# A change to a kernel

A Trainium2 kernel in Tile for eight cores. Each change is traced through the code before it is run; then its result is given, and at the end why.

## The inputs

From the reference program:

~~~python
D_MODEL = 2048
BATCH = 1
SEQ = 256
DEPTH = 1
RMS_EPS = 1e-6
ATTN_HEADS = 16
ATTN_HEAD_DIM = 128
Q_LORA = 512
KV_LORA = 256
IDX_HEADS = 16
IDX_DIM = 64
INDEX_TOPK = 256
Q_BLOCK = 128
SSM_EXPAND = 2
SSM_INNER = SSM_EXPAND * D_MODEL
SSM_HEAD_DIM = 64
SSM_HEADS = SSM_INNER // SSM_HEAD_DIM
SSM_GROUPS = 8
SSM_HEADS_PER_GROUP = SSM_HEADS // SSM_GROUPS
SSM_STATE = 128
SSM_CONV = 4
SSM_CONV_DIM = SSM_INNER + 2 * SSM_GROUPS * SSM_STATE
SSM_CHUNK = 256
PEER_HEADS = 8
PEER_NKEYS = 128
PEER_EXPERTS = PEER_NKEYS * PEER_NKEYS
PEER_KEY_DIM = 128
PEER_TOPK = 16
PEER_BLOCK = 128
IN_WIDTHS = (Q_LORA, KV_LORA, IDX_DIM, IDX_HEADS, SSM_INNER, SSM_CONV_DIM, SSM_HEADS, D_MODEL, D_MODEL)
IN_WIDTH = sum(IN_WIDTHS)
IN_OFFSETS = tuple(int(o) for o in np.cumsum(IN_WIDTHS)[:-1])
kernel_name = "hybrid_dsa_mamba2_peer_block"
~~~

The reference program's inputs, by name, type and shape, before any split over the cores:

~~~text
x: bfloat16 [1, 256, 2048]
g_norm1: bfloat16 [1, 2048]
w_in: bfloat16 [1, 2048, 15248]
g_cq: bfloat16 [1, 512]
g_ckv: bfloat16 [1, 256]
w_uq: bfloat16 [1, 512, 2048]
w_ukv: bfloat16 [1, 256, 4096]
g_qn: bfloat16 [1, 128]
g_kn: bfloat16 [1, 128]
w_iq: bfloat16 [1, 512, 1024]
w_o_attn: bfloat16 [1, 2048, 2048]
conv_w: bfloat16 [1, 4, 6144]
conv_b: bfloat16 [1, 6144]
dt_bias: bfloat16 [1, 64]
a_log: bfloat16 [1, 64]
d_skip: bfloat16 [1, 64]
g_ssm: bfloat16 [1, 4096]
w_o_ssm: bfloat16 [1, 4096, 2048]
w_out: bfloat16 [1, 2048, 2048]
g_norm2: bfloat16 [1, 2048]
w_peer_q: bfloat16 [1, 2048, 2048]
peer_keys: bfloat16 [1, 8, 2, 128, 128]
peer_u: bfloat16 [1, 16384, 2048]
peer_v: bfloat16 [1, 16384, 2048]
~~~

## The kernel

This version passes the check below. Parts that the changes do not touch are left out, as marked.

~~~python
import ml_dtypes
import numpy as np
from concourse import bass, mybir
BF = mybir.dt.bfloat16
F32 = mybir.dt.float32
U32 = mybir.dt.uint32
ALU = mybir.AluOpType
ACT = mybir.ActivationFunctionType
AX = mybir.AxisListType
G8 = [list(range(8))]
EIGHT = ("core_a", "core_b", "hbm")
EPS = 1e-6
NEG = -1.0e30
SENT = -3.0e38
KB = 1024
def input_shard_spec():
    col = (None, None, EIGHT)
    row = (None, EIGHT)
    return {
        "w_uq": col, "w_ukv": col, "w_o_attn": col, "w_o_ssm": col, "w_out": col, "w_peer_q": col,
        "peer_keys": (None, EIGHT, None, None, None),
        "peer_u": (None, EIGHT, None), "peer_v": (None, EIGHT, None),
        "dt_bias": row, "a_log": row, "d_skip": row, "g_ssm": row, "g_norm2": row,
    }
def _tables():
# ... lines 26 to 29 left out
        for tt in range(2):
# ... lines 31 to 39 left out
    fold = np.tile(np.eye(32, dtype=np.float32), (4, 1))
    hm = np.repeat(np.eye(4, dtype=np.float32), 32, axis=0)
    iota = np.tile(np.arange(128, dtype=np.float32), (128, 1))
    const = np.concatenate([fold, hm, iota], axis=1)
    tri = np.where(np.arange(128)[:, None] > np.arange(128)[None, :], NEG, 0.0).astype(np.float32)
    fold8 = np.tile(np.eye(16, dtype=np.float32), (8, 1))
# ... lines 46 to 51 left out
def kernel(tc, ins, outs):
    nc = tc.nc
    V, S, P, T, SY = nc.vector, nc.scalar, nc.gpsimd, nc.tensor, nc.sync
# ... lines 55 to 59 left out
    with tc.manual_schedule(engines={mybir.EngineType.PE, mybir.EngineType.DVE, mybir.EngineType.Activation, mybir.EngineType.Pool}), tc.sbuf_pool(name="small", bufs=1) as sm, tc.sbuf_pool(name="arena", bufs=1) as ar, \
            tc.psum_pool(name="pa", bufs=3) as ppa, tc.psum_pool(name="pf", bufs=5) as ppf:
        def at(shape, dtype, off, name, bufs=1):
            return ar.tile(shape, dtype, name=name, offset=off, bufs=bufs)
        def pa(shape, dtype=F32):
            return ppa.tile(shape, dtype, name="pa", tag="pa")
        def pf(shape, dtype=F32):
            return ppf.tile(shape, dtype, name="pf", tag="pf")
        def allgather(pairs, pattern="R p f -> S p R f", stream=None):
            with tc.collective(replica_groups=G8, shared_outs=[d for d, _ in pairs], sems=1, stream=stream) as cc:
                n = 0
                for d, s in pairs:
                    n += cc.remote_dma_broadcast_einops(d, s, remote_sem=cc.sems[0], repeat=pattern)
                cc.wait_inc(cc.sems[0], n, acquire=[d for d, _ in pairs])
                return cc.last_trigger
        class Region:
            def __init__(self, lo, hi):
                self.cur, self.hi = lo, hi
            def __call__(self, shape, dtype, name, bufs=1):
                n = int(np.prod(shape[1:])) * (4 if dtype in (F32, U32) else 2)
                o = self.cur
                self.cur = o + (n + 31) // 32 * 32 * bufs
                assert self.cur <= self.hi, (name, self.cur, self.hi)
                return at(shape, dtype, o, name, bufs)
        SYNC = mybir.DependencyInfo(mybir.DependencyClass.Sync, mybir.DependencyReason.DATA)
        ORDER = mybir.DependencyInfo(mybir.DependencyClass.NoSync, mybir.DependencyReason.DATA)
        chain = []
        def ld(out, in_, depth=3, behind=None):
            i = SY.dma_start(out=out, in_=in_).ins
            if behind is not None:
                tc.add_manual_dep(i, behind.ins.name, SYNC, reason="behind a send")
            if chain:
                tc.add_manual_dep(i, chain[-1].name, ORDER, reason="load order")
            if len(chain) >= depth:
                tc.add_manual_dep(i, chain[-depth].name, SYNC, reason="load depth")
            chain.append(i)
            return i
        RA = Region(0, 64 * KB)
        RM = Region(152 * KB, 184 * KB)
        WG0 = RA.cur
        RA.cur += 18 * KB
        WG = Region(WG0, WG0 + 18 * KB)
# ... lines 102 to 106 left out
        constb = sm.tile([128, constb_np.shape[1]], BF, name="constb")
        S.dma_start(out=constb[:, 0:256], in_=constb_d[:, 0:256])
# ... lines 109 to 115 left out
        for tt in range(2):
            ld(xt[tt][:], x_d[0, tt * 128:(tt + 1) * 128, :])
        vecs = sm.tile([52, 128], BF, name="vecs")
        S.dma_start(out=vecs[0:16, :], in_=ins["g_norm1"][0, :].rearrange("(k p) -> k p", p=128))
# ... lines 120 to 122 left out
        onesb = sm.tile([128, 1], BF, name="onesb")
        V.memset(onesb[:], 1.0)
        warm = sm.tile([128, 1], BF, name="warm")
        S.activation(warm[:], onesb[:], ACT.Exp)
        mhalf = sm.tile([128, 8], F32, name="mhalf")
        V.memset(mhalf[:], -0.5)
        def wslice(off, per, n):
            return w_in[0, :, bass.ds(pid * per + off, n)].rearrange("(k p) c -> p k c", p=128)
        const = sm.tile([128, const_np.shape[1]], F32, name="const")
# ... lines 132 to 134 left out
        ident = sm.tile([128, 128], F32, name="ident")
        V.tensor_copy(ident[:], identb)
        ident = ident[:]
        ones = sm.tile([128, 128], F32, name="ones")
# ... lines 139 to 149 left out
        g2b = sm.tile([128, 2], BF, name="g2b")
        P.dma_start(out=vecs[46:50, :], in_=ins["g_cq"][0, :].rearrange("(c p) -> c p", p=128))
        P.dma_start(out=vecs[50:52, :], in_=ins["g_ckv"][0, :].rearrange("(c p) -> c p", p=128))
        e1_block = tc.collective(replica_groups=G8, shared_outs=[call[tt][:].rearrange("p (r c) -> p r c", r=8) for tt in range(2)], sems=1)
        e1 = e1_block.__enter__()
        wdt = sm.tile([128, 16, 8], BF, name="wdt")
        hv = sm.tile([8, 2], BF, name="hv")
# ... lines 157 to 176 left out
        percore = sm.tile([128, per_core_np.shape[2]], F32, name="percore")
        pcd = per_core_d[bass.ds(pid, 1), :, :].rearrange("a p f -> (a p) f")
        ld(wdt[:], wslice(11088, 8, 8), depth=4)
        def ldwiq(q, behind=None):
            ld(wiq[:, 2 * q:2 * q + 2, :], ins["w_iq"][0, 256 * q:256 * q + 256, :].rearrange("(k p) c -> p k c", p=128), depth=4, behind=behind)
# ... lines 182 to 190 left out
        ssq = sm.tile([128, 2], F32, name="ssq")
        xb = [[pf([128, 8, 128], BF) for _ in range(2)] for _ in range(2)]
        for tt in range(2):
            for k in range(16):
                T.transpose(xb[tt][k // 8][:, k % 8, :], xt[tt][:, k * 128:(k + 1) * 128], identb)
            if tt == 0:
                T.transpose(gps[:], vecs[0:16, :], identb[0:16, 0:16])
                g1T = sm.tile([128, 16], F32, name="g1T")
# ... lines 199 to 202 left out
        def gmul(k):
            g = g1T[:, k].unsqueeze(2).to_broadcast([128, 8, 106])
            V.tensor_tensor(wgh[:, k], wc[:, k], g, ALU.mult)
            P.tensor_tensor(wgf[:, k], wc[:, k], g, ALU.mult)
        def hts(lo, hi):
            for k in range(lo, hi):
                V.tensor_scalar(hT[:, k, :], xT[:, k, :], g1T[:, k:k + 1], None, ALU.mult)
# ... lines 210 to 218 left out
        vps = pf([128, 52], BF)
        for i, (w, k0) in enumerate(((wgh, 0), (wgh, 8), (wgl, 0), (wgl, 8))):
            for tt in range(2):
                for k in range(k0, k0 + 8):
                    T.matmul(lat[tt][:], lhsT=xT[:, k, tt * 128:(tt + 1) * 128], rhs=w[:, k, :], start=(i == 0 and k == 0), stop=(i == 3 and k == 15))
        ms = sm.tile([128, 2], F32, name="ms")
        V.tensor_scalar(ms[:], ssq[:], 1.0 / 2048, EPS, ALU.mult, ALU.add)
        rst = sm.tile([128, 2], F32, name="rst")
        P.tensor_tensor(rst[:], ms[:], mhalf[:, 0:2], ALU.pow)
        vT = sm.tile([128, 52], F32, name="vT")
        def ccol(i, j):
            return 36 + j if i == 4 else 41 + j if i == 5 else (16 + 4 * j + i if j < 4 else 32 + i)
        def cdiags(*ii, eng=None):
            for i in ii:
                for j in range(4):
                    if eng is None:
                        S.activation(cdiag[:, i, j, :], identb, ACT.Copy, scale=vT[:, ccol(i, j):ccol(i, j) + 1])
                    else:
                        eng.tensor_scalar(cdiag[:, i, j, :], identb, vT[:, ccol(i, j):ccol(i, j) + 1], None, ALU.mult)
        hts(0, 4)
        def htsa(lo, hi):
            for k in range(lo, hi):
                S.activation(hT[:, k, :], xT[:, k, :], ACT.Copy, scale=g1T[:, k:k + 1])
        htsa(11, 13)
        def bcast_diag(col2, eng=None):
            diag = sm.tile([128, 2, 128], F32, name="diag")
            for tt in range(2):
                if eng is None:
                    V.tensor_scalar(diag[:, tt, :], ident, col2[:, tt:tt + 1], None, ALU.mult)
                else:
                    eng.activation(diag[:, tt, :], ident, ACT.Copy, scale=col2[:, tt:tt + 1])
            return diag
        def bcast_mm(diag):
            b = pa([128, 256])
            for tt in range(2):
                T.matmul(b[:, tt * 128:(tt + 1) * 128], lhsT=ones, rhs=diag[:, tt, :], start=True, stop=True)
            return b
        for tt in range(2):
            gate_e1 = V.tensor_scalar(cm[tt][:], lat[tt][:], rst[:, tt:tt + 1], None, ALU.mult)
        call8 = [call[tt][:].rearrange("p (r c) -> p r c", r=8) for tt in range(2)]
        e1.wait_inc(e1.sems[0], sum(e1.remote_dma_broadcast_einops(call8[tt], cm[tt][:], remote_sem=e1.sems[0], repeat="R p f -> S p R f") for tt in range(2)), acquire=call8)
        e1_block.__exit__(None, None, None)
        dg = bcast_diag(rst, S)
# ... lines 262 to 301 left out
        def uload(j, behind=None):
            un[j] = at([128, 4, 512], BF, int(nat[j] * KB), f"un{j}")
            for g in range(4):
                ld(un[j][32 * g:32 * g + 32], ins["peer_u"][0, j * 128:(j + 1) * 128, 512 * g:512 * g + 512].rearrange("(m k) d -> k m d", k=32),
                   depth=8, behind=behind)
        def utrans(*jj):
            for j in jj:
                uT[j] = at([128, 8, 128, 2], BF, int((nat[j - 1] if j else 28) * KB), f"uT{j}")
                src = un[j][:].rearrange("p m d -> p (m d)").bitcast(U32).rearrange("p (m h b i) -> p m b h i", m=4, h=2, b=8)
                dst = uT[j][:].rearrange("p b e z -> p (b e z)").bitcast(U32).rearrange("p (b m k) -> p m b k", b=8, m=4)
                for m in range(4):
                    V.transpose(dst[:, m], src[:, m])
# ... lines 314 to 316 left out
        for q in range(2):
            ld(woa[:, 8 * q:8 * q + 8, :], ins["w_o_attn"][0, 1024 * q:1024 * q + 1024, :].rearrange("(k p) c -> p k c", p=128), depth=8 if q == 0 else 5)
        def proj(i, lo=0, hi=16, b=None):
            if b is None:
                b = pf([128, 256])
            for k in range(lo, hi):
                lw = wbc[i - 4][:, k, :] if i >= 4 else wxs[i // 2][:, k, (i % 2) * 128:(i % 2 + 1) * 128]
                T.matmul(b[:], lhsT=lw, rhs=hT[:, k, :], start=(k == 0), stop=(k == 15))
            return b
        def cin(i, b):
            V.tensor_tensor(cins[i][:, 3:259], b[:], rstb[:], ALU.mult)
        def conv(i):
            c = pf([128, 256])
            for j in range(4):
                T.matmul(c[:], lhsT=cdiag[:, i, j, :], rhs=cins[i][:, j:j + 256], start=(j == 0), stop=(j == 3))
            return c
        def silu(i, c):
            cc = ccol(i, 4)
            S.activation(bct[:, i - 4, :] if i >= 4 else xsT[:, i, :], c[:], ACT.Silu, bias=vT[:, cc:cc + 1])
        def table(func):
            S.activation(warm[:], onesb[:], func)
        def cqscale(cc, hi=True, lo=True):
            d, g, b = (cqT, gqc, cqp[cc // 2][:, cc % 2, :]) if cc < 4 else (ckT, gkc, ckp[:, cc - 4, :])
            c = cc % 4
            if hi:
                S.activation(d[0][:, c, :], b, ACT.Copy, scale=g[:, c:c + 1])
            if lo:
                V.scalar_tensor_tensor(d[1][:, c, :], b, g[:, c:c + 1], d[0][:, c, :], ALU.mult, ALU.subtract)
        def ctrans(c0):
            b = (pf if c0 < 512 else pa)([128, 2, 256])
            for c in range(2):
                for tt in range(2):
                    T.transpose(b[:, c, tt * 128:(tt + 1) * 128], call[tt][:, c0 + c * 128:c0 + (c + 1) * 128], ident)
            return b
        p0 = proj(0)
        rbp = bcast_mm(dg)
        rstb = sm.tile([128, 256], F32, name="rstb")
# ... lines 354 to 356 left out
        dtk = sm.tile([128, 2, 8], F32, name="dtk")
        for tt in range(2):
            for k in range(16):
                T.matmul(dtp[:, tt, :], lhsT=hT[:, k, tt * 128:(tt + 1) * 128], rhs=wdt[:, k, :], start=(k == 0), stop=(k == 15))
        for tt in range(2):
            V.tensor_scalar(dtk[:, tt, :], dtp[:, tt, :], rst[:, tt:tt + 1], None, ALU.mult)
        cdiags(0, eng=V)
        ssc = sm.tile([128, 2, 2], F32, name="ssc")
        cj = RA([128, 512], BF, "cj")
        rsc = sm.tile([128, 2], F32, name="rsc")
        epsr = sm.tile([128, 2, 4], F32, name="epsr")
        WG = Region(WG0, WG0 + 18 * KB)
# ... lines 369 to 375 left out
        for tt in range(2):
# ... lines 377 to 385 left out
        for tt in range(2):
            T.transpose(kxp[:, tt * 128:(tt + 1) * 128], kx2[tt][:].rearrange("p a c -> p (a c)"), ident)
        dtt = pf([8, 256])
        for tt in range(2):
            T.transpose(dtt[:, tt * 128:(tt + 1) * 128], dtk[:, tt, :], ident)
        wb = pa([128, 16])
        for tt in range(2):
            T.matmul(wb[:], lhsT=selx[:, tt, :], rhs=call[tt][:, 832:848], start=(tt == 0), stop=(tt == 1))
        hvf = sm.tile([8, 4], F32, name="hvf")
# ... lines 395 to 400 left out
        wm = sm.tile([128, 2, 2, 4], F32, name="wm")
        w4 = sm.tile([128, 4], F32, name="w4")
        for z in range(2):
            V.tensor_tensor(wm[:, z], wb[:].rearrange("p (g a z) -> p z g a", g=2, a=4)[:, z], hm.unsqueeze(1).to_broadcast([128, 2, 4]), ALU.mult)
        V.tensor_reduce(w4[:], wm[:].rearrange("p z g a -> p (z g) a"), AX.X, ALU.add)
        qb = pa([128, 8, 32])
        for h in range(8):
# ... lines 408 to 418 left out
        S.activation(dcm[:, 2, :], dcm[:, 2, :], ACT.Exp, scale=-1.0)
        P.tensor_scalar(dcm[:, 3, :], dcm[:, 1, :], hvf[:, 0:1], 0.0, ALU.add, ALU.max)
        nat[6], nat[7] = wuqo, RA.cur / KB
        rls = [RA([128, 256], F32, f"rl{i}") for i in range(2)] + [at([128, 256], F32, (128 + i) * KB, f"rl{2 + i}") for i in range(2)]
        def ilogits(i):
            z, g = i // 2, i % 2
            b = pa([128, 256])
            for n, (a, kk) in enumerate(((0, 0), (1, 0), (0, 1))):
                T.matmul(b[:], lhsT=qiT[a][64 * z:64 * z + 64, 4 * g:4 * g + 4, :].rearrange("p h q -> p (h q)"), rhs=kxT[kk][64 * z:64 * z + 64, :], start=(n == 0), stop=(n == 2))
            V.tensor_scalar(rls[i][:], b[:], 0.0, w4[:, i:i + 1], ALU.max, ALU.mult)
# ... lines 429 to 437 left out
        c1 = conv(1)
        P.tensor_tensor(rls[0][:], rls[0][:], rls[1][:], ALU.add)
        V.tensor_tensor(rls[2][:], rls[2][:], rls[3][:], ALU.add)
        V.tensor_tensor(rls[0][:], rls[0][:], rls[2][:], ALU.add)
        S.activation(dcm[:, 2, :], dcm[:, 2, :], ACT.Ln, bias=1.0)
        table(ACT.Silu)
# ... lines 444 to 451 left out
        m8 = sm.tile([32, 8], F32, name="m8")
        V.scalar_tensor_tensor(work[:], nonc, NEG, scp[:], ALU.mult, ALU.add)
        proj(2, 8, 16, p2)
        P.tensor_tensor(dcm[:, 0, :], dcm[:, 2, :], dcm[:, 3, :], ALU.add)
        P.tensor_scalar(dcm[:, 2, :], dcm[:, 0, :], hvf[:, 2:3], -1.0, ALU.mult, ALU.mult)
        def topk():
            for _ in range(8):
                V.max(m8[:], work[:])
                yield
                V.match_replace(work[:], m8[:], work[:], SENT)
                yield
        tk = topk()
        def step(n=1):
            for _ in range(n):
                next(tk, None)
# ... lines 467 to 472 left out
        step(1)
        V.tensor_tensor_scan(dcm[:, 1, :], dcm[:, 4, :], dcm[:, 2, :], 0.0, ALU.mult, ALU.add)
        V.tensor_copy(dch[0:8, :], dcm[:, 1, :])
        P.tensor_tensor(dcm[:, 2, :], dcm[:, 1, :], dch[0:8, :], ALU.subtract)
# ... lines 477 to 495 left out
        for tt in range(2):
            for w in range(2):
                T.transpose(dps[:, tt, w, :], dcm[:, w, tt * 128:(tt + 1) * 128], ident[0:8, 0:8])
        dct = sm.tile([128, 2, 2, 8], F32, name="dct")
# ... lines 500 to 503 left out
        for tt in range(2):
# ... lines 505 to 508 left out
        for tt in range(2):
# ... lines 510 to 515 left out
        mall = sm.tile([128, 2, 256], BF, name="mall")
        allgather([(mall[:, tt, :], m01[16 * tt:16 * tt + 16, :]) for tt in range(2)], "R p f -> S (R p) f")
        V.tensor_scalar(rsc[:], ssc[:, 1], EPS, None, ALU.add)
        P.tensor_tensor(rsc[:], rsc[:], mhalf[:, 0:2], ALU.pow)
        for w in range(2):
            V.tensor_scalar(epsr[:, :, 2 * w:2 * w + 2], ssc[:, w].unsqueeze(2).to_broadcast([128, 2, 2]), EPS, EPS * EPS, ALU.mult, ALU.add)
        c0b = sm.tile([128, 8], F32, name="c0b")
        dif = at([128, 2, 8, 128], F32, 128 * KB, "dif")
# ... lines 524 to 537 left out
        cbp = pf([128, 3, 128])
        for i, (s, t) in enumerate(((0, 0), (1, 1), (0, 1))):
            T.matmul(cbp[:, i, :], lhsT=bct[:, 0, s * 128:(s + 1) * 128], rhs=bct[:, 1, t * 128:(t + 1) * 128], start=True, stop=True)
        cbs = RM([128, 3, 128], BF, "cbs")
        S.copy(cbs[:], cbp[:])
        ex = sm.tile([128, 2, 8], F32, name="ex")
# ... lines 544 to 546 left out
        gq = sm.tile([128, 128], F32, name="gq")
        V.tensor_scalar(gq[:], rv["g_qn"], 128.0 ** -0.5, None, ALU.mult)
        V.tensor_tensor(ex[:, 0, :], ex[:, 0, :], dct[:, 0, 0, :], ALU.mult)
        ss8 = sm.tile([128, 2, 4], F32, name="ss8")
# ... lines 551 to 553 left out
        rs8 = sm.tile([128, 2, 4], F32, name="rs8")
# ... lines 555 to 569 left out
        def qkss(tt, qp, kp):
            for j in range(2):
                S.activation(cj[:, 0:128], qp[:, j, :], ACT.Square, accum_out=ss8[:, tt, j:j + 1], scale=128.0 ** -0.5)
            for j in range(2):
                S.activation(cj[:, 0:128], kp[:, j, 0, :], ACT.Square, accum_out=ss8[:, tt, 2 + j:3 + j], scale=128.0 ** -0.5)
            S.activation(vv[:, tt], kp[:, :, 1, :], ACT.Copy, scale=rsc[:, tt:tt + 1])
            V.tensor_tensor(rs8[:, tt, :], ss8[:, tt, :], epsr[:, tt, :], ALU.add)
            P.tensor_tensor(rs8[:, tt, :], rs8[:, tt, :], mhalf[:, 0:4], ALU.pow)
        def qknorm(tt, qp, kp):
            for j in range(2):
                V.scalar_tensor_tensor(qkn[tt][:, j, :], qp[:, j, :], rs8[:, tt, j:j + 1], gq[:], ALU.mult, ALU.mult)
            for j in range(2):
                V.scalar_tensor_tensor(qkn[tt][:, 2 + j, :], kp[:, j, 0, :], rs8[:, tt, 2 + j:3 + j], rv["g_kn"], ALU.mult, ALU.mult)
# ... lines 583 to 593 left out
        def zproj(tt, lo=0, hi=16, zp=None):
            if zp is None:
                zp = pf([128, 512])
            for k in range(lo, hi):
                T.matmul(zp[:], lhsT=hT[:, k, tt * 128:(tt + 1) * 128], rhs=wz[k // 8][:, k % 8, :], start=(k == 0), stop=(k == 15))
            return zp
        def zgate(tt, zp):
            S.activation(z2[tt][:], zp[:], ACT.Silu, scale=rst[:, tt:tt + 1])
        thg = at([128, 4, 256], F32, 60 * KB, "thg")
        def gate(i, lo=0, hi=16, b=None):
            if b is None:
                b = pf([128, 256])
            for k in range(lo, hi):
                T.matmul(b[:], lhsT=wg[i // 2][:, k, (i % 2) * 128:(i % 2 + 1) * 128], rhs=hT[:, k, :], start=(k == 0), stop=(k == 15))
            return b
        def gtanh(i, b):
            V.tensor_tensor(thg[:, i, :], b[:], rstb[:], ALU.mult)
            S.activation(thg[:, i, :], thg[:, i, :], ACT.Tanh, scale=0.5)
        qkT = [RA([128, 4, 256], BF, f"qkT{i}") for i in range(2)]
        assert RA.cur <= 60 * KB, RA.cur / KB
        def qkt(w):
            b = pa([128, 2, 256])
            for j in range(2):
                for tt in range(2):
                    T.transpose(b[:, j, tt * 128:(tt + 1) * 128], qkn[tt][:, 2 * w + j, :], ident)
            S.copy(qkT[0][:, 2 * w:2 * w + 2, :], b[:])
            V.tensor_tensor(qkT[1][:, 2 * w:2 * w + 2, :], b[:], qkT[0][:, 2 * w:2 * w + 2, :], ALU.subtract)
        ssy = sm.tile([128, 2], F32, name="ssy")
        RZ = Region(128 * KB, 136 * KB)
        y2 = [RZ([128, 512], F32, f"y2_{tt}") for tt in range(2)]
        yj = RZ([128, 512], F32, "yj")
        msy = sm.tile([128, 2], F32, name="msy")
        rsy = sm.tile([128, 2], F32, name="rsy")
        RY = Region(cdiag0, cdiag0 + 6 * KB)
        ysT = [RY([128, 4, 128], BF, f"ysT{tt}") for tt in range(2)]
        yns = [RY([128, 512], BF, f"yn{tt}") for tt in range(2)]
        def yout(tt):
            yp = pf([128, 512])
            for h in range(8):
                T.matmul(yp[:, h * 64:(h + 1) * 64], lhsT=wd[tt][:, h, :], rhs=xdt[tt][:, h, :], start=(h == 0), stop=False)
            T.matmul(yp[:], lhsT=identb, rhs=xd[tt][:].rearrange("p h e -> p (h e)"), start=False, stop=True)
            return yp
        def ysq(tt):
            S.activation(yj[:], y2[tt][:], ACT.Square, accum_out=ssy[:, tt:tt + 1])
        def ypow(tt):
            V.tensor_scalar(msy[:, tt:tt + 1], ssy[:, tt:tt + 1], 1.0 / 512, EPS, ALU.mult, ALU.add)
            P.tensor_tensor(rsy[:, tt:tt + 1], msy[:, tt:tt + 1], mhalf[:, 0:1], ALU.pow)
        def ynorm(tt):
            V.scalar_tensor_tensor(yns[tt][:], y2[tt][:], rsy[:, tt:tt + 1], rv["g_ssm"], ALU.mult, ALU.mult)
        def ytrans(tt):
            b = pf([128, 4, 128], BF)
            for c in range(4):
                T.transpose(b[:, c, :], yns[tt][:, c * 128:(c + 1) * 128], identb)
            return S.copy(ysT[tt][:], b[:])
        atT = sm.tile([128, 2, 256], BF, name="atT")
        lg = [at([128, 2, 256], F32, qkn0 + tt * 2 * KB, f"lg{tt}") for tt in range(2)]
        pb = [at([128, 2, 256], BF, WG0 + (10 + tt) * KB, f"pb{tt}") for tt in range(2)]
        mx = [sm.tile([128, 3, 2], F32, name=f"mx{tt}") for tt in range(2)]
        def attout(tt):
            pT = at([128, 2, 2, 128], BF, WG0 + (8 + tt) * KB, f"pT{tt}")
            tb = pa([128, 2, 2, 128], BF)
            for j in range(2):
                for st in range(tt + 1):
                    T.transpose(tb[:, j, st, :], pb[tt][:, j, st * 128:(st + 1) * 128], identb)
            S.copy(pT[:, :, 0:tt + 1, :], tb[:, :, 0:tt + 1, :])
            return pT
        def attout2(tt, pT):
            ob = pa([128, 2, 128])
            for j in range(2):
                for st in range(tt + 1):
                    T.matmul(ob[:, j, :], lhsT=vv[:, st, j, :], rhs=pT[:, j, st, :], start=(st == 0), stop=(st == tt))
            return S.copy(atT[:, :, tt * 128:(tt + 1) * 128], ob[:])
        zp0 = zproj(0)
        qkss(1, *qk1)
        utrans(0)
        xtok = [RM([128, 8, 64], BF, f"xtok{st}") for st in range(2)]
        xdt = [at([128, 8, 64], BF, (140 + st) * KB, f"xdt{st}") for st in range(3)]
# ... lines 671 to 681 left out
        keys = sm.tile([128, 2, 128], BF, name="keys")
# ... lines 683 to 686 left out
        sall = at([128, 8, 2, 4, 128], BF, 12 * KB, "sall")
        with tc.collective(replica_groups=G8, shared_outs=[aall[:], sall[:, :, 0], sall[:, :, 1]], sems=3, stream="m") as cc:
            def e3a():
                n = cc.remote_dma_broadcast_einops(aall[:], atT[:].rearrange("p j t -> p (j t)"), remote_sem=cc.sems[2], repeat="R p f -> S p R f")
                cc.wait_inc(cc.sems[2], n, acquire=[aall[:]])
            def e3(tt):
                n = cc.remote_dma_broadcast_einops(sall[:, :, tt].rearrange("p r c t -> p r (c t)"), ysT[tt][:].rearrange("p c t -> p (c t)"),
                                                   remote_sem=cc.sems[tt], repeat="R p f -> S p R f")
                cc.wait_inc(cc.sems[tt], n, acquire=[sall[:, :, tt]])
            table(ACT.Silu)
            zgate(0, zp0)
# ... lines 698 to 704 left out
            for tt in range(2):
                sl = 128 * (tt + 1)
                b = pa([128, 2, 256])
                for j in range(2):
                    for n, (a, kk) in enumerate(((0, 0), (1, 0), (0, 1))):
                        T.matmul(b[:, j, 0:sl], lhsT=qkT[a][:, j, tt * 128:(tt + 1) * 128], rhs=qkT[kk][:, 2 + j, 0:sl], start=(n == 0), stop=(n == 2))
                lgb.append(b)
            for tt in range(2):
                sl = 128 * (tt + 1)
                V.scalar_tensor_tensor(lg[tt][:, :, 0:sl], mall[:, tt:tt + 1, 0:sl].to_broadcast([128, 2, sl]), NEG, lgb[tt][:, :, 0:sl], ALU.mult, ALU.add)
                V.tensor_reduce(mx[tt][:, 0, :], lg[tt][:, :, 0:sl], AX.X, ALU.max, negate=True)
                for j in range(2):
                    S.activation(lg[tt][:, j, 0:sl], lg[tt][:, j, 0:sl], ACT.Exp, bias=mx[tt][:, 0, j:j + 1], accum_out=mx[tt][:, 1, j:j + 1])
            def probs(tt):
                sl = 128 * (tt + 1)
                V.reciprocal(mx[tt][:, 2, :], mx[tt][:, 1, :])
                for j in range(2):
                    V.tensor_scalar(pb[tt][:, j, 0:sl], lg[tt][:, j, 0:sl], mx[tt][:, 2, j:j + 1], None, ALU.mult)
# ... lines 723 to 735 left out
            ypow(0)
            V.tensor_tensor(yof, yof, yp1[:], ALU.add)
            ynorm(0)
            V.tensor_tensor(y2[1][:], z2[1][:], yof, ALU.mult)
# ... lines 740 to 754 left out
        gtanh(2, g2_)
        utrans(1)
        g3 = gate(3)
        gtanh(3, g3)
        utrans(2)
        xTown = sm.tile([128, 2, 2, 128], BF, name="xTown")
        xps = pf([128, 2, 2, 128], BF)
        for tt in range(2):
# ... lines 763 to 767 left out
        for q in range(2):
            ld(wout[:, 8 * q:8 * q + 8, :], ins["w_out"][0, 1024 * q:1024 * q + 1024, :].rearrange("(k p) c -> p k c", p=128), depth=8, behind=gate_e3 if q == 0 else None)
        wpq = at([128, 16, 256], BF, 168 * KB, "wpq")
        wpqv = ins["w_peer_q"][0].rearrange("(r b i z) c -> r i b (z c)", r=8, b=8, i=16)
        uload(5)
        uload(6)
        def ldwpq(r, behind=None):
            ld(wpq[16 * r:16 * r + 16].rearrange("p (b z) c -> p b (z c)", z=2), wpqv[r], depth=8, behind=behind)
        for r in range(4):
            ldwpq(r)
        RX = Region(8 * KB, 12 * KB)
        RS = Region(84 * KB, 86 * KB)
# ... lines 780 to 782 left out
        def oattn(tt):
            b = pf([128, 2, 128])
            for mc in range(2):
                for k in range(16):
                    T.matmul(b[:, mc, :], lhsT=woa[:, k, mc * 128:(mc + 1) * 128], rhs=aall[:, k // 2, (k % 2) * 256 + 128 * tt:(k % 2) * 256 + 128 * tt + 128], start=(k == 0), stop=(k == 15))
            tg = thg[:, 0:2, halves[tt]]
            V.scalar_tensor_tensor(tg, tg, 1.0, b[:], ALU.add, ALU.mult)
        def ossm(tt):
            last = []
            for mc in range(2):
                b = pf([128, 128])
                for k in range(32):
                    T.matmul(b[:], lhsT=wos[:, k, mc * 128:(mc + 1) * 128], rhs=sall[:, k // 4, tt, k % 4, :], start=(k == 0), stop=(k == 31))
                tg = thg[:, 2 + mc, halves[tt]]
                V.scalar_tensor_tensor(tg, tg, 1.0, b[:], ALU.add, ALU.mult)
                last.append(V.tensor_tensor(mix[tt][:, mc], thg[:, mc, halves[tt]], tg, ALU.add))
            return last[1]
        mix = [RX([128, 2, 128], BF, f"mix{tt}") for tt in range(2)]
        x1T = [sm.tile([128, 2, 128], F32, name=f"x1T{tt}") for tt in range(2)]
# ... lines 802 to 805 left out
        g2 = sm.tile([128, 2], F32, name="g2")
        V.tensor_copy(g2[:], g2b[:])
        iob = sm.tile([128, 128, 2], BF, name="iob")
        V.tensor_copy(iob[:], iota.unsqueeze(2).to_broadcast([128, 128, 2]))
        def wo(tt):
            for z in range(2):
                b = pf([128, 128])
                for n in range(16):
                    k = 2 * (n % 8) + n // 8
                    T.matmul(b[:], lhsT=wout[:, k, :].rearrange("p (c z) -> p z c", z=2)[:, z, :], rhs=mxall[tt][:, k // 2, k % 2, :], start=(n == 0), stop=(n == 15))
                V.scalar_tensor_tensor(x1T[tt][:, z], b[:], 0.5, xTown[:, tt, z], ALU.mult, ALU.add)
                last = V.tensor_scalar(x1g[tt][:, z], x1T[tt][:, z], g2[:, z:z + 1], None, ALU.mult)
            S.activation(sq[tt][:], x1T[tt][:], ACT.Square)
            return last
        def wosum(tt):
            rb = pa([1, 128])
            for z in range(2):
                T.matmul(rb[:], lhsT=onesb[:], rhs=sq[tt][:, z, :], start=(z == 0), stop=(z == 1))
            S.copy(srow[tt][:], rb[:])
        with tc.collective(replica_groups=G8, shared_outs=[t[:, :, m] for t in mxall for m in range(2)], sems=4, stream="x") as cc:
            def e4(tt):
                n = [cc.remote_dma_broadcast_einops(mxall[tt][:, :, m], mix[tt][:, m], remote_sem=cc.sems[2 * tt + m], repeat="R p f -> S p R f") for m in range(2)]
                for m in range(2):
                    cc.wait_inc(cc.sems[2 * tt + m], n[m], acquire=[mxall[tt][:, :, m]])
            oattn(0)
            utrans(3, 4)
            gate_e4 = ossm(0)
            e4(0)
            oattn(1)
            utrans(5)
            gate_e4 = ossm(1)
            for r in range(4, 8):
                ldwpq(r, behind=gate_e4)
            utrans(6)
            e4(1)
        RQ = Region(20 * KB, 28 * KB)
        qTt = [RQ([128, 2, 256], BF, f"qTt{i}") for i in range(2)]
        ms2 = sm.tile([128, 2], F32, name="ms2")
        rst2 = sm.tile([128, 2], F32, name="rst2")
        scs = [RQ([128, 2, 128], F32, f"sc{tt}") for tt in range(2)]
        def qproj(tt):
            b = pa([128, 2, 128])
            for c in range(2):
                for k in range(16):
                    kk = 2 * (k % 8) + k // 8
                    T.matmul(b[:, c, :], lhsT=wpq[:, kk, c * 128:(c + 1) * 128], rhs=xall[:, tt, k % 8, k // 8, :], start=(k == 0), stop=(k == 15))
            for c in range(2):
                S.copy(qTt[0][:, c, halves[tt]], b[:, c, :])
                V.tensor_tensor(qTt[1][:, c, halves[tt]], b[:, c, :], qTt[0][:, c, halves[tt]], ALU.subtract)
        def rms2(tt):
            rp = pa([128, 1])
            T.matmul(rp[:], lhsT=s8[tt][:], rhs=ones[0:8, 0:1], start=True, stop=True)
            V.tensor_scalar(ms2[:, tt:tt + 1], rp[:], 1.0 / 2048, EPS, ALU.mult, ALU.add)
            P.tensor_tensor(rst2[:, tt:tt + 1], ms2[:, tt:tt + 1], mhalf[:, 0:1], ALU.pow)
        def scores(tt):
            b = pa([128, 2, 128])
            for c in range(2):
                for i in range(2):
                    T.matmul(b[:, c, :], lhsT=qTt[i][:, c, halves[tt]], rhs=keysT[:, c, :], start=(i == 0), stop=(i == 1))
            S.activation(scs[tt][:], b[:], ACT.Copy, scale=rst2[:, tt:tt + 1])
        with tc.collective(replica_groups=G8, shared_outs=[xall[:, tt, :, z] for tt in range(2) for z in range(2)] + [t[:] for t in s8], sems=6, stream="y") as cc:
            def e5(tt):
                n = [cc.remote_dma_broadcast_einops(xall[:, tt, :, z], x1g[tt][:, z], remote_sem=cc.sems[2 * tt + z], repeat="R (b i) f -> S (R i) b f", sizes=dict(i=16)) for z in range(2)]
                for z in range(2):
                    cc.wait_inc(cc.sems[2 * tt + z], n[z], acquire=[xall[:, tt, :, z]])
            def s2(tt):
                n = cc.remote_dma_broadcast_einops(s8[tt][:], srow[tt][:], remote_sem=cc.sems[4 + tt], repeat="R p f -> S (R p) f")
                cc.wait_inc(cc.sems[4 + tt], n, acquire=[s8[tt][:]])
            gate_e5 = wo(0)
            e5(0)
            uload(7, behind=gate_e5)
            kb = pf([128, 2, 128], BF)
            for c in range(2):
                T.transpose(kb[:, c, :], keys[:, c, :], identb)
            keysT = sm.tile([128, 2, 128], BF, name="keysT")
            S.copy(keysT[:], kb[:])
            gate_e5 = wo(1)
            e5(1)
            wosum(0)
            s2(0)
            qproj(0)
            wosum(1)
            s2(1)
            for j in range(8, 16):
                uload(j, behind=gate_e5)
        vnat = [None] * 16
        vslot = [52, 56, 80, 64, 68, 72, 76, 0, 4, 60, 8, 32, 36, 40, 44, 48]
        def vload(j):
            vnat[j] = at([128, 2048], BF, vslot[j] * KB, f"vn{j}")
            ld(vnat[j][:], ins["peer_v"][0, j * 128:(j + 1) * 128, :], depth=8 if j < 2 else 3)
        acts = [at([128, 4, 256], BF, (12 + 2 * i) * KB, f"act{i}") for i in range(4)]
        uts = [RQ([128, 2, 256], F32, f"ut{i}") for i in range(2)]
        def unit(j, tt=None):
            if ub[j // 2] is None:
                ub[j // 2] = pf([128, 2, 256])
            b = ub[j // 2]
            o, r = (slice(0, 256), slice(0, 2)) if tt is None else (halves[tt], tt)
            for k in range(16):
                T.matmul(b[:, j % 2, o], lhsT=uT[j][:, k // 2, :, k % 2], rhs=xall[:, r, k // 2, k % 2, :], start=(k == 0), stop=(k == 15))
        ub = [None] * 8
        def unitact(jp):
            S.activation(acts[jp // 2][:, 2 * (jp % 2):2 * (jp % 2) + 2, :], uts[jp % 2][:], ACT.Gelu)
        def unitdone(jp):
            rb = rstb2[:].unsqueeze(1).to_broadcast([128, 2, 256])
            if jp < 6:
                S.copy(uts[jp % 2][:], ub[jp][:])
                P.tensor_tensor(uts[jp % 2][:], uts[jp % 2][:], rb, ALU.mult)
            else:
                V.tensor_tensor(uts[jp % 2][:], ub[jp][:], rb, ALU.mult)
            if 0 < jp < 7:
                unitact(jp - 1)
            if jp >= 6:
                unitact(jp)
        RR = Region(86 * KB, 88 * KB)
        cand = RR([128, 16, 16], F32, "cand")
        eq = RR([128, 16, 16], F32, "eq")
        res = [sm.tile([128, 3, 16], F32, name=f"res_{tt}") for tt in range(2)]
        def route(tt):
            sc = scs[tt]
            s16 = sm.tile([128, 2, 16], F32, name=f"s16_{tt}")
            i16 = sm.tile([128, 2, 16], U32, name=f"i16_{tt}")
            cc2 = range(2)
            for c in cc2:
                V.max(s16[:, c, 0:8], sc[:, c, :])
            yield
            for c in cc2:
                V.max_index(i16[:, c, 0:8], s16[:, c, 0:8], sc[:, c, :])
            yield
            for c in cc2:
                V.match_replace(sc[:, c, :], s16[:, c, 0:8], sc[:, c, :], SENT)
            yield
            for c in cc2:
                V.max(s16[:, c, 8:16], sc[:, c, :])
            yield
            V.tensor_tensor(cand[:], s16[:, 0, :].unsqueeze(2).to_broadcast([128, 16, 16]),
                            s16[:, 1:2, :].to_broadcast([128, 16, 16]), ALU.add)
            for c in cc2:
                V.max_index(i16[:, c, 8:16], s16[:, c, 8:16], sc[:, c, :])
            yield
            cf = cand[:].rearrange("p a b -> p (a b)")
            tp = sm.tile([128, 16], F32, name=f"tp_{tt}")
            pp = sm.tile([128, 16], U32, name=f"pp_{tt}")
            V.max(tp[:, 0:8], cf)
            i16f = sm.tile([128, 2, 16], F32, name=f"i16f_{tt}")
            V.tensor_copy(i16f[:], i16[:])
            yield
            V.max_index(pp[:, 0:8], tp[:, 0:8], cf)
            ng = sm.tile([128, 3], F32, name="ng", bufs=2)
            V.tensor_scalar(ng[:, 0:1], tp[:, 0:1], -1.0, None, ALU.mult)
            yield
            V.match_replace(cf, tp[:, 0:8], cf, SENT)
            yield
            V.max(tp[:, 8:16], cf)
            yield
            V.max_index(pp[:, 8:16], tp[:, 8:16], cf)
            S.activation(tp[:], tp[:], ACT.Exp, bias=ng[:, 0:1], accum_out=ng[:, 1:2])
            yield
            hl = sm.tile([128, 2, 16], U32, name=f"hl_{tt}")
            V.tensor_scalar(hl[:, 0, :], pp[:], 4, None, ALU.logical_shift_right)
            V.tensor_scalar(hl[:, 1, :], pp[:], 15, None, ALU.bitwise_and)
            hlf = sm.tile([128, 2, 16], F32, name=f"hlf_{tt}")
            V.tensor_copy(hlf[:], hl[:])
            yield
            eqs = (eq, cand)
            for c in cc2:
                V.tensor_tensor(eqs[c][:], hlf[:, c, :].unsqueeze(2).to_broadcast([128, 16, 16]),
                                iota[:, 0:16].unsqueeze(1).to_broadcast([128, 16, 16]), ALU.is_equal)
            yield
            for c in cc2:
                P.tensor_tensor(eqs[c][:], eqs[c][:], i16f[:, c:c + 1, :].to_broadcast([128, 16, 16]), ALU.mult)
            yield
            for c in cc2:
                V.tensor_reduce(res[tt][:, 1 + c, :], eqs[c][:], AX.X, ALU.add)
            V.reciprocal(ng[:, 2:3], ng[:, 1:2])
            V.tensor_scalar(res[tt][:, 0, :], tp[:], ng[:, 2:3], None, ALU.mult)
            yield
        def sendroute(tt):
            b = pa([16, 3, 128])
            for c in range(3):
                T.transpose(b[:, c, :], res[tt][:, c, :], ident)
            rtm = sm.tile([16, 3, 128], BF, name=f"rtm{tt}")
            S.copy(rtm[:], b[:])
            a2a_in("r", [(rts[tt][:], rtm[:], "R k c (S p) -> S (R k) c p")])
        def a2a_in(stream, moves):
            with tc.collective(replica_groups=G8, shared_outs=[d for d, _, _ in moves], sems=1, stream=stream) as cc:
                n = 0
                for d, src, pattern in moves:
                    n += cc.remote_dma_broadcast_einops(d, src, remote_sem=cc.sems[0], rearrange=pattern)
                cc.wait_inc(cc.sems[0], n, acquire=[d for d, _, _ in moves])
        rts = [sm.tile([128, 3, 16], BF, name=f"rt{tt}") for tt in range(2)]
        aoh = [at([128, 8, 128, 2], BF, (176 + 4 * tt) * KB, f"aoh{tt}") for tt in range(2)]
        gr, gs = [None, None], [None, None]
        bohs = [None, None]
        def onehots(tt):
            tv = [rts[tt][:, c, :].rearrange("p (t u) -> p t u", u=2).unsqueeze(2).to_broadcast([128, 8, 128, 2]) for c in range(3)]
            io = iob[:].unsqueeze(1).to_broadcast([128, 8, 128, 2])
            bohs[tt] = at([128, 8, 128, 2], BF, (160 + 4 * tt) * KB, f"boh{tt}")
            V.tensor_tensor(aoh[tt][:], tv[1], io, ALU.is_equal)
            V.tensor_tensor(aoh[tt][:], aoh[tt][:], tv[0], ALU.mult)
            V.tensor_tensor(bohs[tt][:], tv[2], io, ALU.is_equal)
        def gates(tt):
            g = at([128, 8, 16, 16], BF, (120 + 4 * tt) * KB, f"gsend{tt}")
            gr[tt] = at([128, 8, 16, 16], BF, (28, 168)[tt] * KB, f"gr{tt}")
            for q in range(4):
                b = pa([128, 4, 128])
                for t in range(4):
                    T.matmul(b[:, t, :], lhsT=bohs[tt][:, 2 * q + t // 2, :, t % 2], rhs=aoh[tt][:, 2 * q + t // 2, :, t % 2], start=True, stop=True)
                S.copy(g[:].rearrange("j s i p -> j (s i) p")[:, :, 4 * q:4 * q + 4], b[:].rearrange("j p e -> j e p"))
            a2a_in("r", [(gr[tt][:].rearrange("j r i p -> j r (i p)"), g[:].rearrange("j s i p -> j (s i p)"), "R j (S f) -> S j R f")])
        def finish_gates(tt, lo=0, hi=4):
            if lo == 0:
                gs[tt] = at([128, 16, 128], BF, (160 + 4 * tt) * KB, f"gs{tt}")
            for i in range(lo, hi):
                V.tensor_tensor(gs[tt][:, 4 * i:4 * i + 4, :].rearrange("j i (r p) -> j i r p", r=8), gr[tt][:, :, 4 * i:4 * i + 4, :].rearrange("j r i p -> j i r p"),
                                acts[i][:, :, tt * 128:(tt + 1) * 128].rearrange("j i (r p) -> j i r p", r=8), ALU.mult)
        def rsteps(g, n):
            for _ in range(n):
                next(g, None)
        r0, r1 = route(0), route(1)
        unit(0, 0)
        rms2(0)
        scores(0)
        rsteps(r0, 6)
        unit(1, 0)
        unit(2, 0)
        qproj(1)
        rms2(1)
        unit(0, 1)
        scores(1)
        dg = bcast_diag(rst2, S)
        rsteps(r0, 7)
        utrans(7)
        rsteps(r0, 20)
        utrans(8)
        for j in range(16):
            vload(j)
        unit(1, 1)
        unit(2, 1)
        unit(3)
        rbp = bcast_mm(dg)
        rstb2 = sm.tile([128, 256], F32, name="rstb2")
        S.copy(rstb2[:], rbp[:])
        sendroute(0)
        rsteps(r1, 13)
        unit(4)
        unitdone(0)
        utrans(9)
        rsteps(r1, 20)
        unit(5)
        unitdone(1)
        unit(6)
        utrans(10)
        onehots(0)
        sendroute(1)
        unit(7)
        unitdone(2)
        utrans(11)
        gates(0)
        unit(8)
        utrans(12)
        unitdone(3)
        unit(9)
        onehots(1)
        utrans(13)
        unit(10)
        unit(11)
        utrans(14)
        unitdone(4)
        gates(1)
        unit(12)
        utrans(15)
        unit(13)
        unitdone(5)
        unit(14)
        unitdone(6)
        unit(15)
        finish_gates(0, 0, 3)
        unitdone(7)
        finish_gates(0, 3, 4)
        x1p = pa([128, 2, 256])
        for c in range(2):
            for tt in range(2):
                T.transpose(x1p[:, tt, :].rearrange("p (c z) -> p z c", z=2)[:, c, :], x1T[tt][:, c, :], ident)
        x1k = at([128, 2, 256], F32, 172 * KB, "x1k")
        S.copy(x1k[:], x1p[:])
        x1o = [at([16, 8, 256], F32, (144 + 8 * tt) * KB, f"x1o{tt}") for tt in range(2)]
        with tc.collective(replica_groups=G8, shared_outs=[t[:] for t in x1o], sems=1, stream="r") as cc:
            n = 0
            for tt in range(2):
                n += cc.remote_dma_broadcast_einops(x1o[tt][:], x1k[:, tt, :], remote_sem=cc.sems[0], rearrange="R (S p) f -> S p R f")
            cc.wait_inc(cc.sems[0], n, acquire=[t[:] for t in x1o])
        out = outs[0]
        RF = Region(88 * KB, 120 * KB)
        parts = ((0, 0, 2048), (1, 0, 1024), (1, 1024, 512), (1, 1536, 256), (1, 1792, 256))
        ysn = [RF([128, n], BF, f"ysn{i}") for i, (_, _, n) in enumerate(parts)]
        yrv = [RF([128, n], BF, f"yrv{i}") for i, (_, _, n) in enumerate(parts)]
        fall = [RF([128, n], BF, f"fall{i}") for i, (_, _, n) in enumerate(parts)]
        fin = [RF([16, n], BF, f"fin{i}") for i, (_, _, n) in enumerate(parts)]
        def vchunk(i, q, mids=()):
            tt, d0, n = parts[i]
            w = min(n, 512)
            b = pf([128, w])
            mids = dict(mids)
            for j in range(16):
                if j in mids:
                    mids[j]()
                T.matmul(b[:], lhsT=gs[tt][:, j, :], rhs=vnat[j][:, d0 + q * w:d0 + q * w + w], start=(j == 0), stop=(j == 15))
            S.copy(ysn[i][:, q * w:q * w + w // 2], b[:, 0:w // 2])
            V.tensor_copy(ysn[i][:, q * w + w // 2:q * w + w], b[:, w // 2:w])
        def reduce(i, q):
            tt, d0, n = parts[i]
            w = min(n, 512)
            fb = pa([16, w])
            T.matmul(fb[:], lhsT=fold8, rhs=yrv[i][:, q * w:q * w + w], start=True, stop=True)
            V.tensor_tensor(fin[i][:, q * w:q * w + w], fb[:], x1o[tt][:].rearrange("p r f -> p (r f)")[:, d0 + q * w:d0 + q * w + w], ALU.add)
        def red(i, q):
            return lambda: reduce(i, q)
        with tc.collective(replica_groups=G8, shared_outs=[t[:] for t in yrv + fall], sems=10, stream="v") as cc:
            def a2a(i):
                n = cc.remote_dma_broadcast_einops(yrv[i][:], ysn[i][:], remote_sem=cc.sems[i], rearrange="R (S p) f -> S (R p) f")
                cc.wait_inc(cc.sems[i], n, acquire=[yrv[i][:]])
            def gat(i):
                n = cc.remote_dma_broadcast_einops(fall[i][:], fin[i][:], remote_sem=cc.sems[5 + i], repeat="R p f -> S (R p) f")
                cc.wait_inc(cc.sems[5 + i], n, acquire=[fall[i][:]])
            vchunk(0, 0)
            finish_gates(1)
            vchunk(0, 1)
            vchunk(0, 2)
            vchunk(0, 3)
            a2a(0)
            vchunk(1, 0)
            vchunk(1, 1, tuple((4 * q, red(0, q)) for q in range(4)))
            gat(0)
            a2a(1)
            vchunk(2, 0)
            a2a(2)
            vchunk(3, 0, ((0, red(1, 0)), (8, red(1, 1))))
            gat(1)
            a2a(3)
            vchunk(4, 0, ((4, red(2, 0)),))
            gat(2)
            a2a(4)
            for i in (3, 4):
                reduce(i, 0)
                gat(i)
        for i, (tt, d0, n) in enumerate(parts):
            SY.dma_start(out=out[0, tt * 128:(tt + 1) * 128, d0:d0 + n], in_=fall[i][:])
~~~

## The check

Each version is built for the chip and then run in the instruction-level simulator with its race detector on. The run must end, and the outputs must be finite and agree with the reference within bounds. A version can fail by a data race, a semaphore race, a deadlock, NaN or inf, wrong values, a read of memory that it has not written, or a refusal by the build. The simulator fills memory that was never written with NaN and refuses most reads of bytes that still belong to an earlier tile. Tile gives a tile its slot at its first write; tiles of one tag take their slots in the order in which the code first writes them, while other ready work may be reordered; a deadlock over slots is found when the kernel is built.

## Change 1, to the kernel above

~~~diff
--- before.py
+++ after.py
@@ -1045,9 +1045,9 @@
         rbp = bcast_mm(dg)
         rstb2 = sm.tile([128, 256], F32, name="rstb2")
         S.copy(rstb2[:], rbp[:])
-        sendroute(0)
         rsteps(r1, 13)
         unit(4)
+        sendroute(0)
         unitdone(0)
         utrans(9)
         rsteps(r1, 20)
@@ -1055,31 +1055,31 @@
         unitdone(1)
         unit(6)
         utrans(10)
-        onehots(0)
-        sendroute(1)
         unit(7)
         unitdone(2)
+        unit(8)
+        sendroute(1)
         utrans(11)
+        onehots(0)
+        unit(9)
+        unitdone(3)
+        utrans(12)
+        unit(10)
+        utrans(13)
+        onehots(1)
+        unit(11)
+        unitdone(4)
         gates(0)
-        unit(8)
-        utrans(12)
-        unitdone(3)
-        unit(9)
-        onehots(1)
-        utrans(13)
-        unit(10)
-        unit(11)
+        unit(12)
         utrans(14)
-        unitdone(4)
-        gates(1)
-        unit(12)
         utrans(15)
         unit(13)
         unitdone(5)
         unit(14)
         unitdone(6)
+        gates(1)
+        finish_gates(0, 0, 3)
         unit(15)
-        finish_gates(0, 0, 3)
         unitdone(7)
         finish_gates(0, 3, 4)
         x1p = pa([128, 2, 256])
@@ -1088,19 +1088,20 @@
                 T.transpose(x1p[:, tt, :].rearrange("p (c z) -> p z c", z=2)[:, c, :], x1T[tt][:, c, :], ident)
         x1k = at([128, 2, 256], F32, 172 * KB, "x1k")
         S.copy(x1k[:], x1p[:])
-        x1o = [at([16, 8, 256], F32, (144 + 8 * tt) * KB, f"x1o{tt}") for tt in range(2)]
-        with tc.collective(replica_groups=G8, shared_outs=[t[:] for t in x1o], sems=1, stream="r") as cc:
-            n = 0
-            for tt in range(2):
-                n += cc.remote_dma_broadcast_einops(x1o[tt][:], x1k[:, tt, :], remote_sem=cc.sems[0], rearrange="R (S p) f -> S p R f")
-            cc.wait_inc(cc.sems[0], n, acquire=[t[:] for t in x1o])
+        x1o = [at([128, 256], F32, 144 * KB, "x1o0"), at([16, 8, 256], F32, 152 * KB, "x1o1")]
+        a2a_in("r", [(x1o[0][:], x1k[:, 0, :], "R (S p) f -> S (p R) f"), (x1o[1][:], x1k[:, 1, :], "R (S p) f -> S p R f")])
+        x1q = [x1o[0], at([64, 256], F32, 145 * KB, "x1q1")]
+        for c in range(4):
+            SY.dma_start(out=x1q[1][16 * c:16 * c + 16], in_=x1o[1][:, c, :])
         out = outs[0]
         RF = Region(88 * KB, 120 * KB)
         parts = ((0, 0, 2048), (1, 0, 1024), (1, 1024, 512), (1, 1536, 256), (1, 1792, 256))
         ysn = [RF([128, n], BF, f"ysn{i}") for i, (_, _, n) in enumerate(parts)]
-        yrv = [RF([128, n], BF, f"yrv{i}") for i, (_, _, n) in enumerate(parts)]
-        fall = [RF([128, n], BF, f"fall{i}") for i, (_, _, n) in enumerate(parts)]
-        fin = [RF([16, n], BF, f"fin{i}") for i, (_, _, n) in enumerate(parts)]
+        rows2 = (128, 64)
+        yrv = [RF([r, 8, 256], BF, f"yrv{i}") for i, r in enumerate(rows2)] + [RF([128, n], BF, f"yrv{2 + i}") for i, (_, _, n) in enumerate(parts[2:])]
+        fall = [RF([r, 8, 256], BF, f"fall{i}") for i, r in enumerate(rows2)] + [RF([128, n], BF, f"fall{2 + i}") for i, (_, _, n) in enumerate(parts[2:])]
+        fin = [RF([r, 256], BF, f"fin{i}") for i, r in enumerate(rows2)] + [RF([16, n], BF, f"fin{2 + i}") for i, (_, _, n) in enumerate(parts[2:])]
+        fsum = [at([r, 256], F32, (146 + i) * KB, f"fsum{i}") for i, r in enumerate(rows2)]
         def vchunk(i, q, mids=()):
             tt, d0, n = parts[i]
             w = min(n, 512)
@@ -1117,29 +1118,33 @@
             w = min(n, 512)
             fb = pa([16, w])
             T.matmul(fb[:], lhsT=fold8, rhs=yrv[i][:, q * w:q * w + w], start=True, stop=True)
-            V.tensor_tensor(fin[i][:, q * w:q * w + w], fb[:], x1o[tt][:].rearrange("p r f -> p (r f)")[:, d0 + q * w:d0 + q * w + w], ALU.add)
+            V.tensor_tensor(fin[i][:, q * w:q * w + w], fb[:], x1o[1][:].rearrange("p r f -> p (r f)")[:, d0 + q * w:d0 + q * w + w], ALU.add)
         def red(i, q):
             return lambda: reduce(i, q)
+        def vsum(i):
+            V.tensor_reduce(fsum[i][:], yrv[i][:].rearrange("q r f -> q f r"), AX.X, ALU.add)
+            V.tensor_tensor(fin[i][:], fsum[i][:], x1q[i][:], ALU.add)
         with tc.collective(replica_groups=G8, shared_outs=[t[:] for t in yrv + fall], sems=10, stream="v") as cc:
             def a2a(i):
-                n = cc.remote_dma_broadcast_einops(yrv[i][:], ysn[i][:], remote_sem=cc.sems[i], rearrange="R (S p) f -> S (R p) f")
+                n = cc.remote_dma_broadcast_einops(yrv[i][:], ysn[i][:], remote_sem=cc.sems[i],
+                                                   **(dict(rearrange=f"R (S p) (c f) -> S {('(p c)', '(c p)')[i]} R f", sizes=dict(f=256)) if i < 2 else dict(rearrange="R (S p) f -> S (R p) f")))
                 cc.wait_inc(cc.sems[i], n, acquire=[yrv[i][:]])
             def gat(i):
-                n = cc.remote_dma_broadcast_einops(fall[i][:], fin[i][:], remote_sem=cc.sems[5 + i], repeat="R p f -> S (R p) f")
+                n = cc.remote_dma_broadcast_einops(fall[i][:], fin[i][:], remote_sem=cc.sems[5 + i], repeat="R p f -> S p R f" if i < 2 else "R p f -> S (R p) f")
                 cc.wait_inc(cc.sems[5 + i], n, acquire=[fall[i][:]])
-            vchunk(0, 0)
             finish_gates(1)
-            vchunk(0, 1)
-            vchunk(0, 2)
-            vchunk(0, 3)
+            for q in range(4):
+                vchunk(0, q)
             a2a(0)
             vchunk(1, 0)
-            vchunk(1, 1, tuple((4 * q, red(0, q)) for q in range(4)))
+            vsum(0)
+            vchunk(1, 1)
             gat(0)
             a2a(1)
             vchunk(2, 0)
             a2a(2)
-            vchunk(3, 0, ((0, red(1, 0)), (8, red(1, 1))))
+            vsum(1)
+            vchunk(3, 0)
             gat(1)
             a2a(3)
             vchunk(4, 0, ((4, red(2, 0)),))
@@ -1148,5 +1153,8 @@
             for i in (3, 4):
                 reduce(i, 0)
                 gat(i)
-        for i, (tt, d0, n) in enumerate(parts):
+        SY.dma_start(out=out[0, 0:128, :].rearrange("(r p) (c f) -> (p c) r f", p=16, f=256), in_=fall[0][:])
+        for c in range(4):
+            SY.dma_start(out=out[0, 128:256, 256 * c:256 * c + 256].rearrange("(r p) f -> p r f", p=16), in_=fall[1][16 * c:16 * c + 16])
+        for i, (tt, d0, n) in list(enumerate(parts))[2:]:
             SY.dma_start(out=out[0, tt * 128:(tt + 1) * 128, d0:d0 + n], in_=fall[i][:])
~~~

### Trace

1. The hunks, in order.
 - Hunk 1: `sendroute(0)` moves after `rsteps(r1, 13)` and `unit(4)`; it uses one `pa` bank, `rtm0`, `rts[0]`, stream "r".
 - Hunk 2: `onehots`, `sendroute(1)`, `gates`, `finish_gates(0, 0, 3)` move among `unit`, `utrans`, `unitdone`. This touches `aoh`, `boh`, `gsend`, `gr`, `pa` and `pf`.
 - Hunk 3: `x1o[0]` becomes [128,256]; `x1q[1]`, `fsum` are new; `yrv`, `fall`, `fin` 0 and 1 change shape; four SP copies are added.
 - Hunk 4: `vsum` replaces the fold matmuls for parts 0 and 1; the `a2a` and `gat` patterns change; `finish_gates(1)` moves ahead of `vchunk(0, 0)`.
 - Hunk 5: the output stores of parts 0 and 1 are rewritten.

2. Hunk 1. `sendroute(0)` reads `res[0]`. Generator `r0` advances by 6, 7, then 20 before it, so its last block (`V.tensor_scalar(res[tt][:, 0, :], ...)`) is issued. Does `r1` overwrite anything needed? `eq` and `cand` are reused, but `res[tt]`, `s16_{tt}`, `tp_{tt}` are per half. No input of the send is lost.

3. Hunk 2, units against `unitdone`. `unitdone(2)` follows `unit(7)` and needs 4, 5. `unitdone(3)` follows `unit(9)` and needs 6, 7. `unitdone(4)` follows `unit(11)` and needs 8, 9. `unitdone(5)` follows `unit(13)` and `unitdone(6)` follows `unit(14)`, needing 10 to 13. All were written earlier. The transposes also precede: `utrans(11)` before `unit(11)`, 12 and 13 before `unit(12)`, 14 before `unit(14)`, 15 before `unit(15)`.

4. Hunk 2, the `pf` slots. `unit(8)` first writes `ub[4]` after `unitdone(2)` is issued, leaving `ub[3]` and `ub[4]` live. At `unit(14)` the live ones are `ub[6]`, `ub[7]`. At most two or three of five slots are held.

5. Hunk 2, the `pa` slots. `gates(0)` takes four banks from three, so its fourth PE group waits for `S.copy(g[:]...)` of an earlier one. On ScalarE that copy follows `unitdone(4)`: `S.copy(uts[0], ub[4])`, then `unitact(3)`. Those need `unit(9)` and a Pool multiply of `uts[1]`, both issued earlier. For `gates(1)`, ScalarE first runs `unitact(5)` and `unitact(6)`; the latter needs the VectorE multiply from `ub[6]`, written by `unit(12)` and `unit(13)`. No wait points forward.

6. Hunk 2, route data. `sendroute(1)` follows both `rsteps(r1, ...)` calls (13 + 20). `onehots(0)` reads `rts[0]` after `sendroute(0)`; `onehots(1)` reads `rts[1]` after `sendroute(1)`. Stream "r" keeps its order: routes 0 and 1, gates 0 and 1, then x1.

7. Does `finish_gates(0, 0, 3)` read unwritten `acts`? It needs `acts[0..2]`, filled by `unitact(0..5)`. `unitdone(6)` calls `unitact(jp - 1)` = 5 and then 6, and stands before it. `acts[3]` needs 7, and `finish_gates(0, 3, 4)` follows `unitdone(7)`. `gs[0]` at 160 KB covers `boh0`, whose last reader is `gates(0)`, earlier. `gs[1]` at 164 KB covers `boh1`, read in `gates(1)`, also earlier.

8. `gsend0` at 120 KB and `boh0` at 160 KB are now first written later than `utrans(11)` to `utrans(13)`. Could a `uT` share those bytes? `uT[j]` sits at `nat[j-1]`, and most `nat` values are on left-out lines. Writing a later tile later only meets more releases, unless one of `uT[11]`, `uT[12]` or `uT[13]` lies there. This stays undecided.

9. Hunk 3, space. `ysn`: 4096+2048+1024+512+512 = 8192. `yrv`: 4096+4096+1024+512+512 = 10240. `fall`: the same 10240. `fin`: 512+512+1024+512+512 = 3072. The total is 31744 bytes of 32768, so `assert self.cur <= self.hi` holds. Fixed tiles: `x1o0` 144–145, `x1q1` 145–146, `fsum0` 146–147, `fsum1` 147–148, `x1o1` 152–160 KB. They are disjoint and inside the former 144–160 KB range.

10. Hunk 3, the x1 layout. `"R (S p) f -> S (p R) f"` puts token p of core S, column block R, at partition 8p+R. `a2a(0)` with `S (p c) R f` puts token p, column block c, at partition 8p+c, with the contribution of core R in the free dimension. Both index partition 8p + block, so `vsum(0)` adds matching rows. First row: p=0, block 0 gives 0. Last: p=15, block 7 gives 127.

11. Part 1. `ysn[1]` is 1024 wide, so c = 4 and `(c p)` gives 64 partitions, 16c+p. The copies `x1q[1][16 * c:16 * c + 16]` from `x1o[1][:, c, :]` give the same index; c=3 fills 48..63. Who writes `x1o[1]` first? `a2a_in` with its `acquire`, before the SP copies. All 64 rows are written before `vsum(1)`. `reduce` now serves i = 2, 3, 4 only, all tt=1 with `d0` ≥ 1024, so `x1o[1]` is right.

12. Is `vsum` legal? `yrv[i]` viewed as `q f r` is [q,256,8], reduced along the free axis into F32 [q,256]: VectorE, SBUF only. The add takes two SBUF inputs that both start at partition 0, so the Trainium skill's different-quadrant hang on VectorE does not arise. The sum is kept in F32 and rounded once into `fin`. VectorE waits on `a2a(0)`, which needs `vchunk(0, q)` results issued earlier on each core.

13. Are the new remote patterns addressable? The Trainium skill's DMA page says an SBUF-side pattern whose later dimension steps partitions mis-addresses. For part 0 the destination run (p c) is 128 consecutive partitions, while the source is 16 partitions of 2048 elements; each side can lead with its partitions. For part 1, iterating p then c makes the destination step 16 partitions in a later dimension; iterating c then p makes the source do so. If the page's rule holds for these moves too, one descriptor pattern would be wrong; four would be right. `e5` already moves `"R (b i) f -> S (R i) b f"`, where b steps 16 source partitions and lands in the free dimension. Under that rule that move would need a split too, and `n` is the builder's own count. The evidence favours a split, or that the page's rule does not reach these moves, though the inverse direction is not shown.

14. Hunk 4, moves and semaphores. `a2a(i)` uses `sems[i]` and `gat(i)` uses `sems[5 + i]`, ten in all, each used once. `finish_gates(1)` writes `gs[1]` before `vchunk(1, 0)` reads it, and its `acts` are all written. `gat(0)` sends `fin[0]` after `vsum(0)`; `gat(1)` sends `fin[1]` after `vsum(1)`, which follows `a2a(1)`. The `pa` users left are `reduce(2..4)`.

15. Hunk 5. `gat(0)` with `S p R f` gives `fall[0][8p+c, R, f]`, token 16R+p, column 256c+f. The DRAM view `(p c) r f` has p stride 2048 = 8 × 256, so p and c merge at stride 256; r steps 16 × 2048. For part 1 the p stride of 2048 does not merge with four blocks, and the code stores each c by itself from partitions 16c..16c+15: 8 × 256 on both sides. Every column of both halves is covered, with parts 2 to 4 as before.

16. Weighing. Order, slots, bytes, semaphore values and index maps all agree. The riskiest new access is `a2a(1)`'s `(c p)` exchange. `cc.wait_inc(cc.sems[i], n, acquire=[yrv[i][:]])` closes its ordering, and the comparable move in `e5` supports its addressing. Next are the hidden `nat` offsets. The forecast is a pass; wrong values from that pattern, or a refusal of it, are the main alternatives.

Verdict before the run: it passes the check (chance of passing: 75 in 100).

### Result

The version passed the check.

## Why change 1 passed

A near version read memory that it had not written, or went out of bounds:

~~~text
concourse.bass_interp.WorkerFailure: Worker process crashed during simulation: 1 (exit code 1), 2 (exit code 1), 3 (exit code 1), 4 (exit code 1), 5 (exit code 1), 6 (exit code 1), 7 (exit code 1), 8 (exit code 1)
Worker 1 raised ValueError: fall0_2421: access pattern [[16384, 16], [256, 64], [1, 256]] at element offset 0, with 2-byte elements, spans bytes [0, 32768) of each partition, counted from the tensor's first byte there, but the tensor's bytes there are [0, 4096). On trn2 a run past the end does not wrap into the next partition: it lands on whatever is allocated after the tensor in the same one. Keep the access inside the tensor, or allocate one tensor that covers the whole range
[cut]
~~~

From that version to this one:

~~~diff
--- before.py
+++ after.py
@@ -1154,5 +1154,5 @@
                 reduce(i, 0)
                 gat(i)
-        SY.dma_start(out=out[0, 0:128, :].rearrange("(r p) (c f) -> p c r f", p=16, f=256), in_=fall[0][:].rearrange("(p c) r f -> p c r f", p=16))
+        SY.dma_start(out=out[0, 0:128, :].rearrange("(r p) (c f) -> (p c) r f", p=16, f=256), in_=fall[0][:])
         for c in range(4):
             SY.dma_start(out=out[0, 128:256, 256 * c:256 * c + 256].rearrange("(r p) f -> p r f", p=16), in_=fall[1][16 * c:16 * c + 16])
~~~

The place most easily broken is the new store of part 0. `fall[0]` is `[128, 8, 256]` in BF, 4096 bytes per partition, and partition 8p+c holds column block c of tokens 16R+p.

The near version read it through `fall[0][:].rearrange("(p c) r f -> p c r f", p=16)`. That leaves p first and makes c a later dimension that steps whole partitions. The message prints `[[16384, 16], [256, 64], [1, 256]]`: p steps eight rows of 2048 elements, and c and r have merged into 64 steps of 256. The run spans bytes [0, 32768) where the tensor owns [0, 4096). The deciding rule is in the message and in the Trainium skill's page on DMA: an SBUF access takes its partitions from dim 0 alone, and later steps run on inside one partition.

Here the operand is `in_=fall[0][:]`, with all 128 partitions in dim 0. The reordering sits on the DRAM side, `"(r p) (c f) -> (p c) r f"`, where p and c merge because 2048 = 8 × 256. Part 1 has four blocks, whose p and c do not merge, so the loop over c stores 16 partitions, `fall[1][16 * c:16 * c + 16]`, at a time.

The pass also shows that the `(c p)` exchange in `a2a(1)` is accepted and gives right values in the simulator.

On a chip. No chip run of this version is shown, and a pass in the simulator leaves that open.

The trace in hindsight. The forecast was right. Step 15 decided it: it merged p and c at stride 256 on the DRAM side and kept part 1 as four stores. It did not name the one-partition-dimension rule there; step 13 did, for the remote patterns only.

Step 3 is incomplete about its list but not wrong. Step 9's total of 31744 bytes recounts correctly, as do the ten semaphores of step 14. Step 8 is false about `boh0`: `onehots(0)` first writes it after `utrans(11)` but before `utrans(12)` and `utrans(13)`; only `gsend0`, written in `gates(0)`, comes after all three. 

Step 8 rested on left-out `nat` lines and step 13 on a guess that the builder splits the pattern. The result settles the outcome of both for the simulator: no deadlock was reported, and the values agree. Whether and how the builder splits `(c p)` remains unprinted.

To carry over. When a DMA operand in SBUF is reshaped, check that only its first dimension steps partitions, and that any merge needed to achieve this is done on the DRAM side, where the strides must really merge.
